# A change to a kernel

A Trainium2 kernel in raw Bass. Each change is traced through the code before it is run; then its result is given, and at the end why.

## The inputs

From the reference program:

~~~python
D_MODEL = 1024
BATCH = 1
SEQ = 512
DEPTH = 1
CHUNK = 64
Q_BLOCK = 128
MEM_LEN = 256
MIX_WIDTH = D_MODEL
FOX_WIDTH = MIX_WIDTH // 2
FOX_HEAD_DIM = 64
FOX_HEADS = FOX_WIDTH // FOX_HEAD_DIM
GLA_WIDTH = MIX_WIDTH - FOX_WIDTH
GLA_HEADS = 4
GLA_VALUE_DIM = GLA_WIDTH // GLA_HEADS
GLA_KEY_DIM = GLA_VALUE_DIM // 2
GLA_KEY_WIDTH = GLA_HEADS * GLA_KEY_DIM
GLA_GATE_RANK = 16
GLA_TAU = 16.0
XATTN_HEADS = 4
XATTN_HEAD_DIM = D_MODEL // XATTN_HEADS
D_FF = 4 * D_MODEL
EPS = 1e-6
IN_SIZES = (FOX_WIDTH, FOX_WIDTH, FOX_WIDTH, FOX_HEADS,
            GLA_KEY_WIDTH, GLA_KEY_WIDTH, GLA_WIDTH, GLA_GATE_RANK, GLA_WIDTH)
IN_WIDTH = sum(IN_SIZES)
HEAD_DIM = 64
DA_HEADS = 8
DA_V_DIM = 2 * HEAD_DIM
NSA_HEADS = 16
NSA_GROUPS = 2
NSA_HPG = NSA_HEADS // NSA_GROUPS
CMP_BLOCK = 32
CMP_STRIDE = 16
CMP_HIDDEN = 256
SLC_BLOCK = 64
SLC_TOPN = 16
WIN = 512
SLC_Q_BLOCK = 64
D_FF_2 = 2816
ROPE_THETA = 10000.0
NEG_INF = -1e30
FORCE_SCORE = 1e9
NSA_GATE_W = 3 * NSA_HEADS
def setup_inputs(seed=0):
    out = dict(first_inputs(seed))
    for name, value in second_inputs(seed + 1).items():
        if name != "x":
            out[name + "_2"] = value
    return out
def setup_inputs(seed=0):
    import zlib
    import numpy as np
    out = dict(_drawn_inputs(seed))
    spreads = {}
    factors = {'norm_mix_g': 2.891,
     'fox_b_f': 3.05,
     'fox_q_norm_g': 8.0,
     'fox_k_norm_g': 8.0,
     'gla_b_gate': 8.0,
     'gla_out_norm_g': 6.88,
     'norm_xattn_g': 8.0,
     'norm_mem_g': 8.0,
     'xattn_q_norm_g': 8.0,
     'xattn_k_norm_g': 8.0,
     'norm_mlp_g': 3.374,
     'ffn1_norm_2': 4.391,
     'mix_norm_2': 3.837,
     'da_head_norm_2': 35.056,
     'cmp_pos_2': 24.956,
     'ffn2_norm_2': 13.514}
    for name, (base, spread) in spreads.items():
        noise = np.random.default_rng([zlib.crc32(name.encode()), seed]).standard_normal(out[name].shape)
        drawn = base * np.exp(spread * noise) if base else spread * noise
        out[name] = __import__('jax').numpy.asarray(drawn.astype(out[name].dtype))
    for name, factor in factors.items():
        out[name] = (out[name] * factor).astype(out[name].dtype)
    return out
~~~

## The kernel

This version passes the check below. Parts that the changes do not touch are left out, as marked.

~~~python
from contextlib import ExitStack
import numpy as np
import concourse.bass as bass
from concourse import mybir
ALU = mybir.AluOpType
ACT = mybir.ActivationFunctionType
F32 = mybir.dt.float32
F32R = mybir.dt.float32r
AX = mybir.AxisListType
PART = 128
T, M, D = 512, 256, 1024
KT = D // PART
PC = 256
QT = T // PART
HALF = 64
D_FF, D_FF2 = 4096, 2816
CMP_L, CMP_S = 32, 16
NCMP = (T - CMP_L) // CMP_S + 1
# ... lines 19 to 31 left out
P0, at = {}, 0
# ... lines 33 to 36 left out
    P0[name_] = at
# ... lines 38 to 52 left out
NG, NG_XA, NG_NS = len(CAUSAL_GROUPS), 4, 2 + 2 * len(CAUSAL_GROUPS)
CKEY = 32
# ... lines 55 to 59 left out
FINIT = 4
F0 = {"fox": FINIT, "gla": FINIT + 4, "xa": FINIT + 8, "da": FINIT + 16, "ns": FINIT + 24, "end": FINIT + 32}
# ... lines 62 to 107 left out
CONSTS, CAT = constants()
N_ROW_LOADS = len(ROWS) + 2
def build(nc, d, out):
    ctx = ExitStack()
    with ctx:
        def sb(name, shape, dt=F32):
            return ctx.enter_context(nc.sbuf_tensor(name, shape, dt))
        def sem(name):
            return ctx.enter_context(nc.semaphore(name))
        h = sb("h", [PART, KT, T])
        xh = sb("xh", [PART, KT, T], F32R)
        xl = sb("xl", [PART, KT, T], F32R)
# ... lines 120 to 122 left out
        wh = sb("wh", [PART, 2, KT, PC], F32R)
        wl = sb("wl", [PART, 2, KT, PC], F32R)
        cst = sb("cst", [PART, CONSTS.shape[1]])
# ... lines 126 to 154 left out
        pl = [bank("lin0"), bank("lin1")]
        ps = [bank("score0"), bank("score1")]
        pt = [bank("turned0"), bank("turned1")]
        po = [bank("mix0"), bank("mix1")]
        def c_(name, n, rows=PART):
            return cst[0:rows, CAT[name]:CAT[name] + n]
        ident = c_("ident", PART)
# ... lines 162 to 165 left out
        ld_const, ld_rows, ld_x, ld_mem, ld_late = sem("ld_const"), sem("ld_rows"), sem("ld_x"), sem("ld_mem"), sem("ld_late")
        raw_in = [sem("raw_in0"), sem("raw_in1")]
        hi_done, conv_done = sem("hi_done"), sem("conv_done")
        lin_done = sem("lin_done")
        lin_freed = [sem("lin_freed0"), sem("lin_freed1")]
        st_t, st_c = sem("st_t"), sem("st_c")
        nm_sq, nm_ac, nm_mm, nm_std, nm_rs, nm_xn, nm_hi, nm_lo = (sem("nm_" + n) for n in ("sq", "ac", "mm", "std", "rs", "xn", "hi", "lo"))
        hn_mm, hn_std, hn_rs, hn_out = (sem("hn_" + n) for n in ("mm", "std", "rs", "out"))
        ls_a, ls_v = sem("ls_a"), sem("ls_v")
        at_st, at_ks = sem("at_st"), sem("at_ks")
        at_s, at_m, at_p, at_t, at_pt, at_o, at_r, at_cf, at_of = (sem("at_" + n) for n in ("s", "m", "p", "t", "pt", "o", "r", "cf", "of"))
        cs_a, cs_m, cs_s = sem("cs_a"), sem("cs_m"), sem("cs_s")
        fin_n, fin_ss, fin_std, fin_rs = sem("fin_n"), sem("fin_ss"), sem("fin_std"), sem("fin_rs")
        fin_t, fin_g, fin_hi, fin_read = sem("fin_t"), sem("fin_g"), sem("fin_hi"), sem("fin_read")
        rp_t, rp_a, rp_b = sem("rp_t"), sem("rp_a"), sem("rp_b")
        gl_g, gl_st, gl_v, gl_kt, gl_kn, gl_a, gl_at, gl_i, gl_s, gl_oi, gl_on, gl_sv, gl_hi = (
            sem("gl_" + n) for n in ("g", "st", "v", "kt", "kn", "a", "at", "i", "s", "oi", "on", "sv", "hi"))
        ml_u, ml_hi, ml_lo = sem("ml_u"), sem("ml_hi"), sem("ml_lo")
        lam_s, lam_p, lam_d = sem("lam_s"), sem("lam_p"), sem("lam_d")
# ... lines 185 to 190 stand in the diff
        out_t, out_c, out_d = sem("out_t"), sem("out_c"), sem("out_d")
        A = Arena()
        x_in, mem_in, rows_in, lp_in = A(QT, D), A(M // PART, D), A(PART), A(4, HALF)
        A = Arena()
        N_sq, N_xn, N_acc, N_rs = A(2, T), A(2, T), A(T), A(T)
        N_std = N_acc
        N_end = A.at
        F_out, O_nat = A(KT, T), A(QT, D)
        A = Arena()
        SM, PB, PTs = A(2, T), A(2, T), A(2, T)
        att_end = A.at
        A = Arena(att_end)
        X_on = A(2, QT, PART)
        X_q, X_k = A(4, T), A(4, T)
        X_qk, X_v = A(8, T), A(QT, FOX)
# ... lines 206 to 209 left out
        A = Arena()
# ... lines 211 to 213 left out
        G_qk, G_ke, G_v, G_r = A(4, T), A(2, T), A(QT, GLA_VW), A(4, T)
        G_qs, G_ks, G_es, G_vs = A(2, PART), A(2, PART), A(2, PART), A(GLA_VW)
        G_kn, G_at, G_S = A(2, PART), A(2, 2, HALF), A(2, PART)
        G_O = arena[:, 0:QT * GLA_VW].rearrange("p (t n) -> p t n", t=QT)
        assert A.at <= AW - KT * M
        G_lr = [x[0:16, KT - 1, :] for x in (ah, al)]
        A = Arena(att_end)
        C_on, C_q = A(2, QT, M), A(4, T)
# ... lines 222 to 226 left out
        A = Arena(N_end)
        E_t, E_u = A(2, T), A(2, T)
        A = Arena(att_end)
        D_on, D_q, D_k = A(2, QT, PART), A(4, T), A(2, T)
        D_raw, D_t = A(4, T), A(2, T)
        D_V, D_g = A(QT, PC), A(2, T)
        A = Arena(att_end)
        S_on, S_qr, S_q = A(2, QT, PART), A(2, T), A(4, T)
        S_mg = A(KT, T)
        S_kd = A(2, 2, T)
        S_v = A(2, QT, PART)
        S_gate = A(QT, 48)
        S_gs = A(QT, 12)
# ... lines 240 to 245 stand in the diff
        S_bf = SM
        S_kr = PTs
        S_kraw = PB
        B_h, B_l = ([x[:, 2 * a:2 * a + 2, :].rearrange("p a b -> p (a b)")[:, 0:16 * 2 * NCMP].rearrange("p (j g n) -> p j g n", j=16, g=2)
                     for a in range(2)] for x in (ah, al))
        def tiles(w):
            return w.rearrange("(q p) n -> p q n", p=PART)
        w_in, w_in2 = tiles(d["w_in"]), tiles(d["w_in_2"][0])
        w_out, w_out2 = tiles(d["w_out"]), tiles(d["w_out_2"][0])
        xwq, xwkv, xwo = tiles(d["xattn_wq"]), tiles(d["xattn_wkv"]), tiles(d["xattn_wo"])
# ... lines 256 to 261 left out
        def _(sp):
            sp.dma_start(cst[:], d["consts"]).then_inc(ld_const, 16)
# ... lines 264 to 287 left out
            def load(p, s, src):
                if not (isinstance(p, int) and p < 2):
                    sp.wait_ge(conv_done, p - 1)
                    sp.sem_inc(go_sp, 1)
                sp.dma_start(raw[:, s, 0:src.shape[1], 0:src.shape[2]], src).then_inc(raw_in[s], 16)
            def run(p0, n, w, col, rows=KT):
                if n <= 2:
                    for j in range(n):
                        load(p0 + j, (p0 + j) % 2, w[:, 0:rows, col + j * PC:col + (j + 1) * PC])
                    return
                with sp.Fori(0, n // 2) as i:
                    for j in range(2):
                        load(i * 2 + (p0 + j), (p0 + j) % 2, w[:, 0:rows, bass.ds(i * (2 * PC) + (col + j * PC), PC)])
# ... lines 301 to 311 left out
            run(P0["wout"], 4, w_out, 0)
# ... lines 313 to 363 left out
            sp.wait_ge(out_d, 16 * QT)
        @block.gpsimd
        def _(pool):
# ... lines 367 to 369 left out
            def cut(p, s):
                pool.wait_ge(raw_in[s], landed(p, s))
                if not (isinstance(p, int) and p < 2):
                    pool.wait_ge(lin_done, p * 2 - 2)
                nc.gpsimd.tensor_tensor(wh[:, s], raw[:, s], one, ALU.mult).then_inc(hi_done, 1)
                pool.wait_ge(hi_done, p + 1)
                nc.gpsimd.tensor_tensor(wl[:, s], raw[:, s], wh[:, s].bitcast(F32), ALU.subtract).then_inc(conv_done, 1)
# ... lines 377 to 390 left out
        def _(pe):
# ... lines 392 to 396 left out
            def product(o, w, x, first, last):
                nc.tensor.matmul(o, w[0], x[0], start=first, stop=False)
                nc.tensor.matmul(o, w[0], x[1], start=False, stop=False)
                return nc.tensor.matmul(o, w[1], x[0], start=False, stop=last)
            def begin(p, c):
                if not (isinstance(p, int) and p == 0):
                    pe.wait_ge(lin_freed[c], p)
            def panel_t(p, s, act, n=T, kt=KT, m=PART, each=None, paired=False):
                pe.wait_ge(conv_done, p + 1)
                if paired:
                    begin(p, 0)
                    begin(p, 1)
                    for k in range(kt):
                        each(k)
                        for c in range(2):
                            cols = slice(c * PART, (c + 1) * PART)
                            mm = product(pl[c][:, 0:n], (wh[:, s, k, cols], wl[:, s, k, cols]), (act[0][:, k, 0:n], act[1][:, k, 0:n]), k == 0, k == kt - 1)
                            if k == kt - 1:
                                mm.then_inc(lin_done, 1)
                    return
                for c in range(2):
                    begin(p, c)
                    mc = m if isinstance(m, int) else m[c]
                    for k in range(kt):
                        if each and c == 0:
                            each(k)
                        cols = slice(c * PART, c * PART + mc)
                        mm = product(pl[c][0:mc, 0:n], (wh[:, s, k, cols], wl[:, s, k, cols]),
                                     (act[0][:, k, 0:n], act[1][:, k, 0:n]), k == 0, k == kt - 1)
                    mm.then_inc(lin_done, 1)
            def panel_n(p, s, act, cols=(0, PC), tiles_=((0, 1), (2, 3)), only=None, between=None):
                pe.wait_ge(conv_done, p + 1)
                for c in range(2) if only is None else (only,):
                    if c and between:
                        between()
                    begin(p, c)
                    n = cols[1] - cols[0]
                    for j, t in enumerate(tiles_[c]):
                        for k in range(KT):
                            tok = slice(t * PART, (t + 1) * PART)
                            mm = product(pl[c][:, j * n:(j + 1) * n], (act[0][:, k, tok], act[1][:, k, tok]),
                                         (wh[:, s, k, cols[0]:cols[1]], wl[:, s, k, cols[0]:cols[1]]), k == 0, k == KT - 1)
                    mm.then_inc(lin_done, 1)
            X, Y = (xh, xl), (ah, al)
# ... lines 441 to 447 left out
            def groups(U, gs):
                n = len(gs)
                for s in range(n + 3):
                    if s < n:
                        pe.wait_ge(at_m, U + (s - 1))
                        for u in gs[s]:
                            for a, (q, k) in enumerate(u["qk"]):
                                mm = nc.tensor.matmul(ps[s % 2][:, u["col"]:u["col"] + u["nk"]], q, k, start=(a == 0), stop=(a == len(u["qk"]) - 1))
                        mm.then_inc(at_s, 1)
                    j = s - 2
                    if 0 <= j < n:
                        pe.wait_ge(at_p, U + (j + 1))
                        pe.wait_ge(at_pt, U + (j - 1))
                        for lo in range(0, width(gs[j]), PART):
                            mm = nc.tensor.transpose(pt[j % 2][:, lo:lo + PART], PB[:, j % 2, lo:lo + PART], ident)
                        mm.then_inc(at_t, 1)
                    j = s - 3
                    if j >= 0:
                        pe.wait_ge(at_pt, U + (j + 1))
                        pe.wait_ge(at_of, U + (j - 1))
                        for u in gs[j]:
                            for o, dv, los, v in u["pv"]:
                                for b, lo in enumerate(los):
                                    mm = nc.tensor.matmul(po[j % 2][:, o:o + dv], PTs[:, j % 2, lo:lo + PART], v[b], start=(b == 0), stop=(b == len(los) - 1))
                        mm.then_inc(at_o, 1)
# ... lines 473 to 484 left out
            def turn_back(F, src, at=0):
                f = at % 2
                pe.wait_ge(fin_read, F - 1)
                for t in range(QT):
                    mm = nc.tensor.transpose(pt[f][:, t * PART:(t + 1) * PART], src[:, t, :], ident)
                mm.then_inc(fin_t, 1)
            pe.wait_ge(ld_const, 16)
            pe.wait_ge(ld_rows, 16 * N_ROW_LOADS)
            nc.tensor.transpose(pt[0][:, 0:NROWS], rows_in[0:NROWS, :], cst[0:NROWS, CAT["ident"]:CAT["ident"] + NROWS]).then_inc(st_t, 1)
            pe.wait_ge(ld_x, 16)
            for g in range(1, 17):
# ... lines 496 to 502 left out
                for t in range(src.shape[1]):
                    mm = nc.tensor.transpose(pt[g % 2][:, t * PART:(t + 1) * PART], src[:, t, k * PART:(k + 1) * PART], ident)
                mm.then_inc(st_t, 1)
            def head_sums(j, tile_sq, lhs):
                if j >= 2:
                    pe.wait_ge(hn_std, j - 1)
                for a, sq in enumerate(tile_sq):
                    mm = nc.tensor.matmul(po[j % 2][:, 0:sq.shape[-1]], lhs, sq, start=(a == 0), stop=(a == len(tile_sq) - 1))
                mm.then_inc(hn_mm, 1)
# ... lines 512 to 517 left out
            for p in range(P0["fqk"], P0["fv"]):
                panel_t(p, p % 2, X)
                if p > P0["fqk"]:
                    fox_sums(p - 1)
            for p in range(P0["fv"], P0["fv"] + 2):
                panel_n(p, p % 2, X)
# ... lines 524 to 526 left out
            nc.tensor.matmul(ps[0][:, 0:1], cst[0:1, CAT["ones"]:CAT["ones"] + PART], lam[0:1, 2:3], start=True, stop=True).then_inc(lam_p, 1)
            pe.wait_ge(lam_d, 1)
            with pe.Fori(0, 2) as i:
                pe.wait_ge(at_st, i + (A0["fox"] + 1))
                pe.wait_ge(at_ks, i + (A0["fox"] + 1))
                pe.wait_ge(fin_read, i * 2 + F0["fox"])
# ... lines 533 to 536 left out
                for pr in range(2):
                    turn_back(i * 2 + (F0["fox"] + pr), X_on[:, pr], pr)
            pe.wait_ge(fin_read, F0["gla"])
# ... lines 540 to 542 left out
            for a in range(2):
                for n in range(2):
                    mm = nc.tensor.matmul(po[a][:, :], gate2[0:16, a * PART:(a + 1) * PART], G_lr[n].bitcast(F32), start=(n == 0), stop=(n == 1))
                mm.then_inc(gl_g, 1)
            for j in range(2):
                panel_t(p + j, (p + j) % 2, X)
            for j in range(2):
                panel_n(P0["gv"] + j, (P0["gv"] + j) % 2, X)
            for j in range(2):
                panel_t(P0["gr"] + j, (P0["gr"] + j) % 2, X)
            with pe.Fori(0, QT) as i:
                pe.wait_ge(gl_st, i + 1)
                pe.sem_inc(go_pe, 1)
                for a in range(2):
                    mm = nc.tensor.transpose(pt[0][:, a * PART:(a + 1) * PART], G_es[:, a, :], ident)
                mm.then_inc(gl_kt, 1)
                for c in range(2):
                    for hd in range(4):
# ... lines 561 to 563 left out
                        mm = nc.tensor.matmul(ps[b][tk, a * HALF:(a + 1) * HALF], G_ks[r, a, tk], G_qs[r, a, tk], start=True, stop=True)
                mm.then_inc(gl_a, 1)
# ... lines 566 to 569 left out
                for c in range(2):
# ... lines 571 to 574 left out
                        a, b = hd // 2, hd % 2
                        r = slice(b * HALF, (b + 1) * HALF)
                        nc.tensor.matmul(po[b][tk, a * PART:(a + 1) * PART], G_qs[r, a, tk], G_S[r, a, :], start=True, stop=True)
                    for hd in range(4):
                        a, b = hd // 2, hd % 2
                        nc.tensor.matmul(pt[c][tk, hd * PART:(hd + 1) * PART], G_at[tk, b, a, :], G_vs[tk, hd * PART:(hd + 1) * PART], start=True, stop=True)
                    for hd in range(4):
                        a, b = hd // 2, hd % 2
                        r = slice(b * HALF, (b + 1) * HALF)
                        mm = nc.tensor.matmul(ps[c][r, 256 + a * PART:256 + (a + 1) * PART], G_kn[tk, a, r], G_vs[tk, hd * PART:(hd + 1) * PART], start=True, stop=True)
                    mm.then_inc(gl_i, 1)
# ... lines 586 to 594 stand in the diff
                for c in range(2):
                    pe.wait_ge(lin_freed[c], p + 1)
                head_sums(j, [C_sq[:, c, 0:n] for c in range(2)], ones)
            for j in range(4):
                p = P0["xk"] + j
                panel_t(p, p % 2, Y, n=M, each=normed("mem"), paired=j == 0)
                if j == 0:
                    mean("xattn")
                if j == 1:
                    pe.wait_ge(nm_std, NORM["xattn"] + 1)
                if j:
                    pair_sums(p - 1, 8 + j - 1, M)
            for j in range(4):
                p = P0["xq"] + j
                panel_t(p, p % 2, X, each=normed("xattn"), paired=j == 0)
# ... lines 610 to 613 left out
            for j in range(4):
                p = P0["xv"] + j
                panel_n(p, p % 2, Y, tiles_=((0,), (1,)))
                if j == 0:
                    pair_sums(p - 1, 12 + 3, T)
            with pe.Fori(0, 2) as i:
                pe.wait_ge(at_st, i + (A0["xa"] + 1))
                pe.wait_ge(fin_read, i * 4 + F0["xa"])
                U = i * NG_XA + U0["xa"]
                gs = []
                for hd in range(2):
                    for t0 in (0, 2):
                        gs.append([dict(qk=[(C_q[:, 2 * hd + a, (t0 + n) * PART:(t0 + n + 1) * PART],
                                             C_K[:, bass.ds(i * 4 + (2 * hd + a), 1), :].rearrange("p a n -> p (a n)")) for a in range(2)],
                                        col=n * M, nk=M, pv=[(n * M, M, [n * M, n * M + PART], [C_V[:, b, bass.ds(i * (2 * M) + hd * M, M)] for b in range(2)])])
                                   for n in range(2)])
                groups(U, gs)
# ... lines 631 to 639 stand in the diff
                    panel_t(r * 8 + (P0["mlp"] + j), (P0["mlp"] + j) % 2, X, each=normed("mlp"), paired=j == 0)
                for j in range(4):
                    panel_t(r * 8 + (P0["mlp"] + 4 + j), (P0["mlp"] + j) % 2, Y,
                            each=(lambda k: pe.wait_ge(ml_lo, r * 8 + (MLP0["mlp"] + k + 1))) if j == 0 else None)
            def ffn(name):
                mean(name)
                p0, m0 = P0[name], MLP0[name]
                with pe.Fori(0, 2) as r:
                    for j in range(8):
                        panel_t(r * 12 + (p0 + j), (p0 + j) % 2, X, each=normed(name), paired=j == 0)
                    for j in range(4):
                        panel_t(r * 12 + (p0 + 8 + j), (p0 + j) % 2, Y,
                                each=(lambda k: pe.wait_ge(ml_lo, r * 8 + (m0 + k + 1))) if j == 0 else None)
                for j in range(6):
                    panel_t(p0 + 24 + j, (p0 + j) % 2, X)
                for j in range(4):
                    panel_t(p0 + 30 + j, (p0 + j) % 2, Y, kt=6, each=(lambda k: pe.wait_ge(ml_lo, m0 + 16 + k + 1)) if j == 0 else None)
# ... lines 657 to 660 left out
            with pe.Fori(0, 2) as r:
                for e in range(2):
                    p = r * 6 + (P0["da"] + 3 * e)
                    sl = (P0["da"] + 3 * e) % 2
                    it = r * 2 + e
                    U = it * NG + U0["da"]
                    panel_t(p, sl, X, each=normed("mix2"), paired=e == 0)
                    if e:
                        pe.wait_ge(fin_rs, it + 1)
                        for pr in range(2):
                            turn_back(it * 2 + (F0["da"] - 2 + pr), D_on[:, pr], pr)
                    panel_t(p + 1, 1 - sl, X)
                    for c in range(2):
                        pe.wait_ge(lin_freed[c], p + 1)
                        rotate(ps[c], D_raw[:, c, :])
# ... lines 676 to 679 left out
                    panel_n(p + 2, sl, X, between=rotate_keys)
                    pe.wait_ge(at_st, it + (A0["da"] + 1))
                    for c in range(2):
                        pe.wait_ge(lin_freed[c], p + 3)
                    pe.wait_ge(fin_read, it * 2 + F0["da"])
                    groups(U, causal_groups(lambda pr, a, tok: D_q[:, 2 * pr + a, tok], lambda pr, a, nk: D_k[:, pr, 0:nk],
                                            lambda pr, a, b: D_V[:, b, pr * PART:(pr + 1) * PART], PART))
                pe.wait_ge(fin_rs, it + 2)
                for pr in range(2):
                    turn_back(it * 2 + (F0["da"] + pr), D_on[:, pr], pr)
            def alternate(p0, outputs):
                with pe.Fori(0, 4) as i:
                    panel_t(i * 2 + p0, p0 % 2, X)
                    pe.wait_ge(fin_read, outputs)
                    panel_t(i * 2 + (p0 + 1), (p0 + 1) % 2, Y)
            alternate(P0["mda"], F0["ns"])
# ... lines 696 to 712 stand in the diff
                    pe.wait_ge(conv_done, q + 1)
                    for c in range(2):
                        if part == 0:
                            begin(q, c)
                        if part == 0 and c == 0:
                            pe.wait_ge(cb_lo, 2 * a + 2)
                        for k in range(KT):
                            j = part * KT + k
                            cols = slice(c * PART, (c + 1) * PART)
                            mm = product(pl[c][:, 0:2 * NCMP], (wh[:, q % 2, k, cols], wl[:, q % 2, k, cols]),
                                         (B_h[a][:, j].rearrange("p g n -> p (g n)"), B_l[a][:, j].rearrange("p g n -> p (g n)")), j == 0, j == 15)
                        mm.then_inc(lin_done, 1)
# ... lines 725 to 728 left out
            for c in range(2):
                mm = nc.tensor.matmul(po[0][:, 0:2 * NCMP], S_w2k[:, c, :], S_h1[:, 0, c, :], start=(c == 0), stop=(c == 1))
            mm.then_inc(cb_o, 1)
            for g in range(2):
                for c in range(2):
                    mm = nc.tensor.matmul(po[1][0:NCMP, g * HALF:(g + 1) * HALF], S_h1[:, 1, c, g * NCMP:(g + 1) * NCMP], S_w2v[:, c, :],
                                          start=(c == 0), stop=(c == 1))
            mm.then_inc(cb_o, 1)
            pe.wait_ge(cb_k, 2)
            with pe.Fori(0, 2) as g:
                kv = bass.ds(g, 1)
                for e in range(2):
# ... lines 741 to 743 left out
                    panel_t(p, (P0["nq"] + e) % 2, X)
                    if e:
                        pe.wait_ge(at_of, U)
                        for pr in range(2):
                            turn_back(it * 2 + (F0["ns"] - 2 + pr), S_on[:, pr], pr)
# ... lines 749 to 751 left out
                    pe.wait_ge(fin_read, it * 2 + F0["ns"])
                    pe.wait_ge(at_st, it + (A0["ns"] + 1))
                    gs = []
                    for pr in range(2):
                        gs.append([dict(qk=[(S_qr[:, pr, t * PART:(t + 1) * PART], S_kc[:, kv, :].rearrange("p a n -> p (a n)"))], col=t * 2 * CKEY, nk=2 * CKEY,
                                        pv=[(t // 2 * PC, PC, [t // 2 * PART], [S_vc[:, kv].rearrange("p a n d -> p (a n d)")])] if t % 2 else [])
                                   for t in range(QT)])
                    for br in range(2):
                        gs += causal_groups(lambda pr, a, tok: S_q[:, 2 * pr + a, tok], lambda pr, a, nk: S_kd[:, br, kv, 0:nk].rearrange("p a n -> p (a n)"),
                                            lambda pr, a, b: S_v[:, br, b, bass.ds(g * HALF, HALF)], HALF)
                    groups(U, gs)
                pe.wait_ge(at_of, U + NG_NS)
                for pr in range(2):
                    turn_back(it * 2 + (F0["ns"] + pr), S_on[:, pr], pr)
            alternate(P0["mnsa"], F0["end"])
            for j in range(4):
                panel_t(P0["wout2"] + j, (P0["wout2"] + j) % 2, Y, each=lambda k: pe.wait_ge(mg_lo, k + 1), paired=j == 0)
# ... lines 769 to 771 left out
            for g in range(2 * QT):
# ... lines 773 to 775 left out
                for f in range(4):
                    mm = nc.tensor.transpose(pt[g % 2][:, f * PART:(f + 1) * PART], F_out[:, f0 + f, t * PART:(t + 1) * PART], ident)
                mm.then_inc(out_t, 1)
        @block.scalar
        def _(act):
# ... lines 781 to 784 left out
            def tile(p, c):
                act.wait_ge(lin_done, p * 2 + (c + 1))
            def dyn(buf, e):
                return buf[:, bass.ds(e, 1), :].rearrange("p a n -> p (a n)")
            def evac(p, c, dst, func=ACT.Copy, rows=PART, n=T, **kw):
                tile(p, c)
                nc.scalar.activation(dst, pl[c][0:rows, 0:n], func, **kw).then_inc(lin_freed[c], 1)
# ... lines 792 to 803 left out
            def norm_high(name, dst, n=T, after=None, ks=range(KT)):
                if after:
                    act.wait_ge(lin_done, 2 * after)
                for k in ks:
                    act.wait_ge(nm_xn, 8 * NORM[name] + k + 1)
                    nc.scalar.activation(dst[:, k, 0:n], N_xn[:, k % 2, 0:n], ACT.Copy).then_inc(nm_hi, 1)
# ... lines 810 to 816 left out
            def groups(U, gs):
                n = len(gs)
                for s in range(n + 2):
                    if s < n:
# ... lines 821 to 825 left out
                        for m, nk in enumerate(nks):
                            cols = slice(col, col + nk)
# ... lines 828 to 835 left out
                    if j >= 0:
# ... lines 837 to 840 left out
                        nc.scalar.activation(PTs[:, j % 2, 0:w], pt[j % 2][:, 0:w], ACT.Copy).then_inc(at_pt, 1)
# ... lines 842 to 847 left out
            def finish(F, dst, at=0):
                act.wait_ge(fin_t, F + 1)
                act.sem_inc(go_act, 1)
                nc.scalar.activation(dst, pt[at % 2][:, :], ACT.Copy).then_inc(fin_hi, 1)
            act.wait_ge(st_t, 1)
            nc.scalar.activation(gT[:], pt[0][:, 0:NROWS], ACT.Copy).then_inc(st_c, 1)
            for g in range(1, 17):
# ... lines 855 to 859 left out
                nc.scalar.activation(dst, pt[g % 2][:, 0:n], ACT.Copy).then_inc(st_c, 1)
# ... lines 861 to 872 left out
            nc.scalar.activation(G_lr[0], pl[1][0:16, :], ACT.Copy).then_inc(gl_hi, 1)
# ... lines 874 to 879 left out
            for p in range(P0["fqk"], P0["fv"] + 2):
                for c in range(2):
                    tile(p, c)
                    if p < P0["fv"]:
# ... lines 884 to 887 left out
                        nc.scalar.activation(H_sq[:, c, :], pl[c][:, :], ACT.Square).then_inc(lin_freed[c], 1)
                    else:
                        j = p - P0["fv"]
                        nc.scalar.activation(X_v[:, 2 * c:2 * c + 2, j * PC:(j + 1) * PC], pl[c][:, :].rearrange("p (a n) -> p a n", a=2),
                                             ACT.Copy).then_inc(lin_freed[c], 1)
# ... lines 893 to 927 left out
            for j in range(2):
                for c in range(2):
                    p = P0["gv"] + j
                    tile(p, c)
                    nc.scalar.activation(G_v[:, 2 * c:2 * c + 2, j * PC:(j + 1) * PC], pl[c][:, :].rearrange("p (a n) -> p a n", a=2),
                                         ACT.Copy).then_inc(lin_freed[c], 1)
# ... lines 934 to 936 left out
            with act.Fori(0, QT) as i:
                act.wait_ge(gl_i, i * 2 + 2)
                act.sem_inc(go_act, 1)
                nc.scalar.activation(G_vs, dyn(G_v, i), ACT.Copy).then_inc(gl_v, 1)
                act.wait_ge(gl_i, i * 2 + 4)
                act.sem_inc(go_act, 1)
                for c in range(2):
                    rows = slice(c * HALF, (c + 1) * HALF)
                    op = nc.scalar.activation(dyn(G_O[rows], i), pt[c][rows, :], ACT.Copy)
                op.then_inc(gl_on, 1)
            act.wait_ge(gl_oi, QT)
# ... lines 948 to 953 left out
            for hd in range(4):
                act.wait_ge(fin_g, hd + 1)
                nc.scalar.activation(ah[:, 4 + hd, :], G_r[:, hd, :], ACT.Copy).then_inc(fin_hi, 1)
            squares("mem", memT, lambda k: act.wait_ge(fin_read, F0["gla"] + 4), n=M)
# ... lines 958 to 961 left out
            def evac_pair(p, j, dst, n):
                for c in range(2):
# ... lines 964 to 967 left out
                    nc.scalar.activation(C_sq[:, c, 0:n], pl[c][:, 0:n], ACT.Square).then_inc(lin_freed[c], 1)
# ... lines 969 to 986 left out
                groups(i * NG_XA + U0["xa"], [([M, M], -1.0, 2 * n) for n in range(NG_XA)])
# ... lines 988 to 990 left out
            with act.Fori(0, D_FF // D) as r:
                for j in range(4):
                    for c in range(2):
# ... lines 994 to 998 left out
                        nc.scalar.activation(E_t[:, c, :], pl[c][:, :], ACT.Relu).then_inc(lin_freed[c], 1)
                        act.wait_ge(ml_u, m + 1)
                        nc.scalar.activation(ah[:, k, :], E_u[:, c, :], ACT.Copy).then_inc(ml_hi, 1)
            def gated(p, m, j):
                for c in range(2):
# ... lines 1004 to 1006 left out
                    nc.scalar.activation(E_t[:, c, :], pl[c][:, :], ACT.Silu).then_inc(lin_freed[c], 1)
                for c in range(2):
                    act.wait_ge(lin_freed[c], p + 2)
                    act.sem_inc(go_act, 1)
                    nc.scalar.activation(ah[:, 2 * j + c, :], E_u[:, c, :], ACT.Copy).then_inc(ml_hi, 1)
# ... lines 1012 to 1021 left out
            def da_parts(it):
                for pr in range(2):
                    act.wait_ge(fin_g, it * 2 + (4 + pr + 1))
                    act.sem_inc(go_act, 1)
                    nc.scalar.activation(dyn(ah, it * 2 + pr), D_g[:, pr, :], ACT.Copy).then_inc(fin_hi, 1)
            with act.Fori(0, 2) as r:
                for e in range(2):
                    p = r * 6 + (P0["da"] + 3 * e)
                    it = r * 2 + e
                    for c in range(2):
                        act.wait_ge(at_st, it + A0["da"])
                        evac(p, c, D_raw[:, c, :])
                    if e:
                        da_parts(r * 2)
                    for c in range(2):
                        evac(p + 1, c, D_raw[:, 2 + c, :])
                    act.wait_ge(at_o, it * NG + U0["da"])
                    for c in range(2):
                        tile(p + 2, c)
                        act.sem_inc(go_act, 1)
                        nc.scalar.activation(D_V[:, 2 * c:2 * c + 2, :], pl[c][:, :].rearrange("p (a n) -> p a n", a=2), ACT.Copy).then_inc(lin_freed[c], 1)
                    groups(it * NG + U0["da"], causal_groups())
                    act.wait_ge(at_of, it * NG + (U0["da"] + NG))
                    act.sem_inc(go_act, 1)
                    for pr in range(2):
                        for t in range(QT):
                            op = nc.scalar.activation(D_g[:, pr, t * PART:(t + 1) * PART], D_on[:, pr, t, :], ACT.Square,
                                                      accum_out=hss[:, QT * pr + t:QT * pr + t + 1])
# ... lines 1050 to 1053 left out
            def gates(p0):
                with act.Fori(0, 4) as i:
                    for c in range(2):
# ... lines 1057 to 1059 left out
                        nc.scalar.activation(S_sg[:, c, :], pl[c][:, :], ACT.Sigmoid).then_inc(lin_freed[c], 1)
            gates(P0["mda"])
            p = P0["kv"]
            for a in range(2):
                tile(p, a)
                for g in range(2):
                    r = slice(g * HALF, (g + 1) * HALF)
                    nc.scalar.activation(S_x2[0:HALF, 2 * a + g, :], pl[a][r, :], ACT.Copy)
                    op = nc.scalar.activation(S_x2[HALF:PART, 2 * a + g, 0:T - 1], pl[a][r, 1:T], ACT.Copy)
                op.then_inc(lin_freed[a], 1)
            for j in range(4):
                act.wait_ge(cb_f, j + 1)
# ... lines 1072 to 1083 stand in the diff
                    act.sem_inc(lin_freed[c], 1)
                    nc.scalar.activation(S_h1[:, a, c, :], pl[c][:, 0:2 * NCMP], ACT.Gelu_apprx_tanh).then_inc(lin_freed[c], 1)
            act.wait_ge(cb_o, 1)
            act.wait_ge(zero_s, 3)
            for a in range(2):
                half = slice(a * HALF, (a + 1) * HALF)
                op = nc.scalar.activation(S_kc[half, :, a * CKEY:a * CKEY + NCMP], po[0][half, 0:2 * NCMP].rearrange("p (g n) -> p g n", g=2), ACT.Copy)
            op.then_inc(cb_k, 1)
            act.wait_ge(cb_o, 2)
            for n in range(4):
                op = nc.scalar.activation(S_vc[n * CKEY:n * CKEY + NCMP, :, n, :], po[1][0:NCMP, 0:2 * HALF].rearrange("p (g n) -> p g n", g=2), ACT.Copy)
            op.then_inc(cb_k, 1)
            def ns_parts(it):
                for pr in range(2):
                    finish(it * 2 + (F0["ns"] + pr), dyn(ah, it * 2 + pr), pr)
            with act.Fori(0, 2) as g:
                for e in range(2):
# ... lines 1101 to 1103 left out
                    for c in range(2):
                        evac(it + P0["nq"], c, S_qr[:, c, :])
                    if e:
                        ns_parts(g * 2)
                    groups(it * NG_NS + U0["ns"], [([QT * 2 * CKEY], float(HALF) ** -0.5, None)] * 2 + causal_groups(0) + causal_groups(16))
                ns_parts(g * 2 + 1)
            gates(P0["mnsa"])
            act.wait_ge(lin_done, 2 * P0["wout2"])
            for k in range(KT):
                act.wait_ge(mg_t, 2 + k + 1)
                nc.scalar.activation(ah[:, k, :], S_mg[:, k, :], ACT.Copy).then_inc(mg_hi, 1)
            ffn("ffn2", P0["wout2"])
            norm("final", after(P0["ffn2"] + 30), dst=None)
            for g in range(2 * QT):
                act.wait_ge(out_t, g + 1)
                nc.scalar.activation(O_nat[:, g // 2, (g % 2) * 512:(g % 2 + 1) * 512], pt[g % 2][:, :], ACT.Copy).then_inc(out_c, 1)
        @block.vector
        def _(dve):
# ... lines 1122 to 1125 left out
            dve.sem_inc(fin_read, FINIT)
# ... lines 1127 to 1132 left out
            def tile(p, c):
                dve.wait_ge(lin_done, p * 2 + (c + 1))
# ... lines 1135 to 1144 left out
            def norm(name, gain, src=h, n=T, dst=(xh, xl)):
# ... lines 1146 to 1173 left out
            def add(p, c, hk, scale):
                tile(p, c)
                if scale == 1.0:
                    nc.vector.tensor_tensor(hk, pl[c][:, :], hk, ALU.add).then_inc(lin_freed[c], 1)
                else:
                    nc.vector.scalar_tensor_tensor(hk, pl[c][:, :], scale, hk, ALU.mult, ALU.add).then_inc(lin_freed[c], 1)
            def groups(U, gs, out, coefs=None):
                n = len(gs)
                for s in range(n + 3):
# ... lines 1183 to 1188 left out
                    if 0 <= j < n and "cmp" in gs[j]:
                        nc.vector.tensor_reduce(rsum[:, gs[j]["at"][0]:gs[j]["at"][1]], PB[:, j % 2, 0:gs[j]["w"]].rearrange("p (u k) -> p u k", k=CKEY),
                                                AX.X, ALU.add).then_inc(cs_s, 1)
# ... lines 1192 to 1261 left out
            nc.vector.tensor_copy(lam[:, 3:4], ps[0][:, 0:1]).then_inc(lam_d, 1)
            dve.wait_ge(hn_out, 8)
            with dve.Fori(0, 2) as i:
                dve.wait_ge(at_s, i * NG + U0["fox"])
                dve.sem_inc(go_dve, 1)
                for n in range(4):
# ... lines 1268 to 1270 left out
                    rows = slice(HALF, HALF + 8)
# ... lines 1272 to 1305 left out
            for c in range(2):
                dve.wait_ge(lin_freed[c], P0["wout"])
            with dve.Fori(0, QT) as i:
# ... lines 1309 to 1316 left out
                nc.vector.tensor_copy(G_kn.rearrange("p a n -> p (a n)"), pt[0][:, 0:2 * PART]).then_inc(gl_kn, 1)
# ... lines 1318 to 1341 left out
            nc.vector.tensor_tensor(on, on, hinv[:].unsqueeze(2).to_broadcast([PART, 4 * QT, PART]), ALU.mult).then_inc(fin_rs, 1)
            for hd in range(4):
                dve.wait_ge(fin_t, F0["gla"] + hd + 1)
                nc.vector.scalar_tensor_tensor(G_r[:, hd, :], pt[hd % 2][:, :], gcol("gla_out_norm_g", hd), G_r[:, hd, :], ALU.mult, ALU.mult).then_inc(fin_g, 1)
                dve.wait_ge(fin_hi, F0["gla"] + hd + 1)
# ... lines 1347 to 1364 left out
            with dve.Fori(0, 2) as i:
                dve.wait_ge(at_s, i * NG_XA + U0["xa"])
# ... lines 1367 to 1374 left out
                groups(i * NG_XA + U0["xa"], gs, out_xa)
# ... lines 1376 to 1395 left out
            def gated(p, m, j):
                for c in range(2):
# ... lines 1398 to 1401 left out
                    nc.vector.tensor_tensor(E_u[:, c, :], pl[c][:, :], E_t[:, c, :], ALU.mult).then_inc(lin_freed[c], 1)
# ... lines 1403 to 1419 left out
            def da_parts(it):
                for pr in range(2):
                    dve.wait_ge(fin_t, it * 2 + (F0["da"] + pr + 1))
                    dve.sem_inc(go_dve, 1)
                    gain = gT[:, bass.ds(it * 2 + (ROWS["da_head_norm_2"] + pr), 1)]
                    nc.vector.tensor_scalar(D_g[:, pr, :], pt[pr][:, :], gain, 1.0 - LAM_INIT, ALU.mult, ALU.mult).then_inc(fin_g, 1)
                for pr in range(2):
                    dve.wait_ge(fin_hi, it * 2 + (F0["da"] + pr + 1))
                    low(dyn(al, it * 2 + pr), D_g[:, pr, :], dyn(ah, it * 2 + pr), fin_read)
            def da_rope(it, which, src, rot, add):
                for c in range(2):
                    dve.wait_ge(rp_t, it * 4 + (R0["da"] + 2 * which + c + 1))
# ... lines 1432 to 1434 left out
                for c in range(2):
                    dve.wait_ge(rp_a, it * 4 + (RA0["da"] + 2 * which + c + 1))
# ... lines 1437 to 1440 left out
            with dve.Fori(0, 2) as r:
                for e in range(2):
# ... lines 1443 to 1450 left out
                    da_rope(it, 0, D_raw[:, 0:2], ps, add_q).then_inc(rp_b, 1)
# ... lines 1452 to 1460 left out
                    def out_da(j):
                        a = CAUSAL_GROUPS[j][0][1]
                        if a:
                            dve.wait_ge(at_of, U + j)
                            dve.wait_ge(at_cf, it * (NG // 2) + (CF0["da"] + j // 2 + 1))
# ... lines 1466 to 1480 left out
                    nc.vector.tensor_tensor(on, on, hinv[:, 0:8].unsqueeze(2).to_broadcast([PART, 2 * QT, PART]), ALU.mult).then_inc(fin_rs, 1)
                da_parts(r * 2 + 1)
            def merge(p0, adds):
                with dve.Fori(0, 4) as i:
                    for c in range(2):
# ... lines 1486 to 1492 left out
                        nc.vector.tensor_tensor(SM[:, c, :] if adds else mg, pl[c][:, :], S_sg[:, c, :], ALU.mult).then_inc(lin_freed[c], 1)
# ... lines 1494 to 1511 left out
            for br in range(2):
                dve.wait_ge(lin_freed[0], p + 2 + br)
                nc.vector.tensor_tensor(S_kr[:, br, :], S_kraw[:, br, :], cos, ALU.mult)
                dve.wait_ge(rp_t, R0["kv"] + br + 1)
                op = nc.vector.tensor_tensor(parts[br], po[br][:, :], sin, ALU.mult)
            op.then_inc(rp_a, 1)
            dve.wait_ge(rp_a, RA0["kv"] + 1)
            for br in range(2):
                op = nc.vector.tensor_tensor(S_kr[:, br, :], S_kr[:, br, :], parts[br], ALU.add)
            op.then_inc(rp_b, 1)
            dve.wait_ge(rp_b, 4 + 1)
            for br in range(2):
                for g in range(2):
# ... lines 1525 to 1532 stand in the diff
            dve.wait_ge(zero_s, 3)
            dve.wait_ge(cb_lo, 4)
            nc.vector.memset(S_q, 0.0).then_inc(zero_s, 1)
            dve.wait_ge(zero_s, 4)
            dve.wait_ge(cb_k, 2)
            cmpm = c_("cmpmask", QT * 2 * CKEY)
            def ns_parts(it):
                for pr in range(2):
                    finish(it * 2 + (F0["ns"] + pr), dyn(ah, it * 2 + pr), dyn(al, it * 2 + pr), pr)
            with dve.Fori(0, 2) as g:
                for e in range(2):
# ... lines 1544 to 1558 left out
                    nc.vector.tensor_copy(S_gs, S_gate[:, :, bass.ds(g * 24 + 12 * e, 12)]).then_inc(at_st, 1)
                    dve.wait_ge(at_st, it + (A0["ns"] + 1))
                    dve.sem_inc(go_dve, 1)
                    def cmp_scores(s):
                        w, n = QT * 2 * CKEY, it * 2 + s
                        sm = SM[:, s % 2, 0:w]
                        tiles_ = sm.rearrange("p (u k) -> p u k", k=CKEY)
                        top = negm[:, 32 + 8 * s:40 + 8 * s]
                        nc.vector.tensor_tensor(sm, ps[s % 2][:, 0:w], cmpm, ALU.add).then_inc(cs_a, 1)
                        dve.wait_ge(cs_a, n + 1)
                        dve.sem_inc(go_dve, 1)
                        nc.vector.tensor_reduce(top, tiles_, AX.X, ALU.max).then_inc(cs_m, 1)
                        dve.wait_ge(cs_m, n + 1)
                        dve.sem_inc(go_dve, 1)
                        nc.vector.tensor_tensor(tiles_, tiles_, top.unsqueeze(2).to_broadcast([PART, 2 * QT, CKEY]), ALU.subtract).then_inc(at_m, 1)
                    gs = [dict(scores=cmp_scores, cmp=it * 2 + pr, at=(32 + 8 * pr, 40 + 8 * pr), w=QT * 2 * CKEY) for pr in range(2)]
                    gs += causal_groups(0) + causal_groups(16)
                    def coef_ns(j):
# ... lines 1577 to 1580 left out
                        else:
                            br = 1 + (j - 2) // NG
                            for m, (pr, a, t, _) in enumerate(CAUSAL_GROUPS[(j - 2) % NG]):
                                col = 6 * pr + 3 * a + br
                                op = nc.vector.tensor_tensor(coef[:, lo + m:lo + m + 1], rinv[:, lo + m:lo + m + 1], S_gs[:, t, col:col + 1], ALU.mult)
                        op.then_inc(at_cf, 1)
                    def out_ns(j):
                        lo, hi = gs[j]["at"]
                        dve.wait_ge(at_cf, it * NG_NS + (CF0["ns"] + j + 1))
                        if j < 2:
                            dve.sem_inc(go_dve, 1)
                            op = nc.vector.tensor_tensor(S_on[:, j].rearrange("p t (a d) -> p (t a) d", d=HALF), po[j % 2][:, :].rearrange("p (u d) -> p u d", d=HALF),
                                                         coef[:, lo:hi].unsqueeze(2).to_broadcast([PART, 2 * QT, HALF]), ALU.mult)
                        else:
                            dve.wait_ge(at_of, U + j)
                            dve.sem_inc(go_dve, 1)
                            for m, (pr, a, t, _) in enumerate(CAUSAL_GROUPS[(j - 2) % NG]):
                                o = S_on[:, pr, t, a * HALF:(a + 1) * HALF]
# ... lines 1599 to 1627 left out
~~~

## The check

Each version is built for the chip and then run in the instruction-level simulator with its race detector on. The run must end, and the outputs must be finite and agree with the reference within bounds. A version can fail by a data race, a semaphore race, a deadlock, NaN or inf, wrong values, a read of memory that it has not written, or a refusal by the build. The simulator fills memory that was never written with NaN and refuses most reads of bytes that still belong to an earlier tile. The race detector takes semaphore waits and drains, with what follows from them, as order. Queue order serves between TensorE's matmuls and transposes, except in the row-tile case below; on another engine it does not order a compute instruction's write after an earlier compute instruction's read, whatever the distance. It also counts as data races, when nothing orders them, two engines on one PSUM bank and 32-partition quadrant, reads included; two matmuls from different row tiles of one tiling mode into one bank and quadrant; and two Pool instructions in which different Q7 cores both read or both write the same 16 partitions, the cores being counted from each operand's start partition. A wait on an engine's compute instruction covers its earlier compute instructions. Most reads of SBUF or PSUM bytes last written under another tensor's name are refused, padding included.

## Change 1, to the kernel above

~~~diff
--- before.py
+++ after.py
@@ -185,6 +185,7 @@
         mg_sg, mg_t, mg_hi, mg_lo = sem("mg_sg"), sem("mg_t"), sem("mg_hi"), sem("mg_lo")
         cb_f, cb_hi, cb_lo, cb_o, cb_k = (sem("cb_" + n) for n in ("f", "hi", "lo", "o", "k"))
         kd = sem("kd")
+        vt_t, vt_c = sem("vt_t"), sem("vt_c")
         raw_zero = sem("raw_zero")
         go_sp, go_pool, go_pe, go_act, go_dve = sem("go_sp"), sem("go_pool"), sem("go_pe"), sem("go_act"), sem("go_dve")
         zero_s = sem("zero_s")
@@ -240,6 +241,8 @@
         S_kc, S_vc = A(2, 2 * CKEY), A(2, 4, HALF)
         S_w2k, S_w2v = A(2, PART), A(2, HALF)
         S_h1 = A(2, 2, 2 * NCMP)
+        S_gT = A(T)
+        S_vT = S_on.rearrange("p a t n -> p a (t n)")
         assert A.at <= AW, A.at
         S_sg = PB
         S_x2 = S_q
@@ -586,9 +589,8 @@
             pe.wait_ge(fin_rs, 1)
             for hd in range(4):
                 turn_back(F0["gla"] + hd, G_O[:, :, hd * PART:(hd + 1) * PART], hd)
-            pe.wait_ge(fin_read, F0["gla"] + 4)
             for j in range(4):
-                panel_t(P0["wout"] + j, (P0["wout"] + j) % 2, Y)
+                panel_t(P0["wout"] + j, (P0["wout"] + j) % 2, Y, each=lambda k: pe.wait_ge(fin_read, F0["gla"] + max(k - 3, 0)), paired=j == 0)
                 if j == 0:
                     mean("mem", M)
             def pair_sums(p, j, n):
@@ -631,9 +633,8 @@
                 pe.wait_ge(at_of, U + NG_XA)
                 for f in range(4):
                     turn_back(i * 4 + (F0["xa"] + f), C_on[:, f // 2, :, (f % 2) * PART:(f % 2 + 1) * PART], f)
-            pe.wait_ge(fin_read, F0["da"])
             for j in range(4):
-                panel_t(P0["xo"] + j, (P0["xo"] + j) % 2, Y)
+                panel_t(P0["xo"] + j, (P0["xo"] + j) % 2, Y, each=lambda k: pe.wait_ge(fin_read, F0["xa"] + k + 1), paired=j == 0)
             mean("mlp")
             with pe.Fori(0, D_FF // D) as r:
                 for j in range(4):
@@ -696,17 +697,25 @@
             p = P0["kv"]
             panel_t(p, p % 2, X)
             for br in range(2):
-                q = p + 1 + br
-                pe.wait_ge(conv_done, q + 1)
-                begin(q, 0)
-                for k in range(KT):
-                    mm = product(pl[0][:, :], (wh[:, q % 2, k, 0:PART], wl[:, q % 2, k, 0:PART]), (xh[:, k, :], xl[:, k, :]), k == 0, k == KT - 1)
-                mm.then_inc(lin_done, 1)
-                panel_n(q, q % 2, X, cols=(PART, 2 * PART), tiles_=(None, (0, 1, 2, 3)), only=1)
-            panel_n(p + 3, (p + 3) % 2, X, cols=(0, 48))
+                panel_t(p + 1 + br, (p + 1 + br) % 2, X)
+            q = p + 3
+            pe.wait_ge(conv_done, q + 1)
+            begin(q, 0)
+            for k in range(KT):
+                mm = product(pl[0][0:48, :], (wh[:, q % 2, k, 0:48], wl[:, q % 2, k, 0:48]), (xh[:, k, :], xl[:, k, :]), k == 0, k == KT - 1)
+            mm.then_inc(lin_done, 2)
+            for br in range(2):
+                pe.wait_ge(lin_freed[1], p + 2 + br)
+                for t in range(QT):
+                    mm = nc.tensor.transpose(pt[br][:, t * PART:(t + 1) * PART], S_vT[:, br, t * PART:(t + 1) * PART], ident)
+                mm.then_inc(vt_t, 1)
             for br in range(2):
                 pe.wait_ge(lin_freed[0], p + 2 + br)
                 rotate(po[br], S_kraw[:, br, :])
+            pe.wait_ge(lin_freed[0], p + 4)
+            for t in range(QT):
+                mm = nc.tensor.transpose(ps[0][:, t * 48:(t + 1) * 48], S_gT[0:48, t * PART:(t + 1) * PART], cst[0:48, CAT["ident"]:CAT["ident"] + 48])
+            mm.then_inc(vt_t, 1)
             for a in range(2):
                 for part in range(2):
                     q = P0["cmp"] + 2 * a + part
@@ -1072,12 +1081,14 @@
                 nc.scalar.activation(B_h[j // 2][:, :, j % 2, :], S_bf[:, j % 2, 0:16 * NCMP].rearrange("p (j n) -> p j n", j=16), ACT.Copy).then_inc(cb_hi, 1)
             for br in range(2):
                 evac(p + 1 + br, 0, S_kraw[:, br, :])
-                tile(p + 1 + br, 1)
-                nc.scalar.activation(S_v[:, br], pl[1][:, :].rearrange("p (a n) -> p a n", a=QT), ACT.Copy).then_inc(lin_freed[1], 1)
-            for c in range(2):
-                tile(p + 3, c)
-                nc.scalar.activation(S_gate[:, 2 * c:2 * c + 2, :], pl[c][:, 0:96].rearrange("p (a n) -> p a n", a=2),
-                                     ACT.Sigmoid).then_inc(lin_freed[c], 1)
+                evac(p + 1 + br, 1, S_vT[:, br, :])
+            evac(p + 3, 0, S_gT[0:48, :], ACT.Sigmoid, rows=48)
+            for br in range(2):
+                act.wait_ge(vt_t, br + 1)
+                nc.scalar.activation(S_v[:, br].rearrange("p a n -> p (a n)"), pt[br][:, :], ACT.Copy).then_inc(vt_c, 1)
+            act.sem_inc(lin_freed[1], 1)
+            act.wait_ge(vt_t, 3)
+            nc.scalar.activation(S_gate.rearrange("p a n -> p (a n)"), ps[0][:, 0:QT * 48], ACT.Copy).then_inc(vt_c, 1)
             for a in range(2):
                 for c in range(2):
                     tile(P0["cmp"] + 2 * a + 1, c)
@@ -1525,8 +1536,7 @@
                     for a in range(2):
                         op = nc.vector.tensor_copy(S_kd[a * HALF:(a + 1) * HALF, br, g, :], S_kr[g * HALF:(g + 1) * HALF, br, :])
             op.then_inc(kd, 1)
-            for c in range(2):
-                dve.wait_ge(lin_freed[c], p + 4)
+            dve.wait_ge(vt_c, 3)
             nc.vector.tensor_scalar(S_gate[:, 0, 0:48:3], S_gate[:, 0, 0:48:3], c_("cmpany", 1), None, ALU.mult)
             nc.vector.memset(S_kc, 0.0)
             nc.vector.memset(S_vc, 0.0).then_inc(zero_s, 2)
~~~

### Trace

1. The diff, hunk by hunk.
- Semaphores: adds `vt_t`, `vt_c`.
- Arena: adds `S_gT = A(T)`, and `S_vT`, a view of `S_on` as [128, 2, 512].
- PE, `wout`: drops `wait_ge(fin_read, F0["gla"] + 4)`; adds a per-k wait `F0["gla"] + max(k - 3, 0)`, paired at j == 0; reads `ah`/`al`, banks `pl[0]`, `pl[1]`.
- PE, `xo`: drops `wait_ge(fin_read, F0["da"])`; adds a per-k wait `F0["xa"] + k + 1`.
- PE, `kv`: panels p+1, p+2 become `panel_t`; panel p+3 becomes one 48-row product with `lin_done` += 2; new transposes into `pt[0]`, `pt[1]`, `ps[0]`, counted on `vt_t`.
- ACT: evacuates into `S_vT` and `S_gT`; copies `pt[br]` to `S_v` and `ps[0]` to `S_gate`, counted on `vt_c`; adds a bare `sem_inc(lin_freed[1], 1)`.
- DVE: `wait_ge(vt_c, 3)` replaces the two `lin_freed[c] >= p + 4` waits.

2. `wout` waits. F0: fox 4, gla 8, xa 12, da 20, ns 28, end 36. The wait value by k: k = 0..3 gives 8; k = 4 gives 9; k = 5, 10; k = 6, 11; k = 7, 12. The fox phase writes tiles 0..3 and takes `fin_read` from 4 to 8 (`pe.wait_ge(fin_read, F0["gla"])` stands before the GLA work). ACT writes `ah[:, 4 + hd, :]` for hd = 0..3, so tile 4+hd is complete at 8 + hd + 1. Does k = 4 wait for enough? It needs hd = 0, value 9: it waits for 9. k = 7 needs 12, the old constant. The DVE increments after `dve.wait_ge(fin_hi, F0["gla"] + hd + 1)` are left out; `da_parts` shows the pattern, `low(..., fin_read)` after the `fin_hi` wait, one per tile. The counts agree. For j = 1..3 the same `each` runs at c == 0 with values already met.

3. What else did the removed `wout` wait hold back? In the paired branch, `begin(p, 0)` and `begin(p, 1)` precede all matmuls, so both `pl` banks are freed. Each bank has its own group with `first` at k == 0, so interleaving c does not mix written-bits. `lin_done` gets c = 0 then c = 1 at k = 7: two increments, order unchanged. `mean("mem", M)` follows panel j = 0, so it still comes after the k = 7 wait for 12. `G_lr` is tile 7 of `ah`/`al`, read only after that same wait. Nothing is uncovered.

4. `xo` waits. Values 13 (k = 0), 16 (k = 3), 20 (k = 7); 20 equals `F0["da"]`. `turn_back(i * 4 + (F0["xa"] + f), ...)` numbers finish i*4+f, complete at 12 + i*4 + f + 1. The lines naming the destination tile are left out; with tile index i*4+f the wait is exact. `mean("mlp")` follows all four panels as before.

5. `kv` panels, p = `P0["kv"]`. `panel_t(p+1)`: `begin(p+1, c)` waits `lin_freed[c] >= p+1`, given by ACT's `op.then_inc(lin_freed[a], 1)`. ACT then runs `evac(p+1, 0)`, `evac(p+1, 1)` (both counts p+2), then p+2 (both p+3). Panel p+3: `begin(q, 0)` waits `lin_freed[0] >= p+3`; `lin_done` jumps from 2p+6 to 2p+8. `evac(p+3, 0)` waits 2(p+3)+1 = 2p+7, met by the jump; `cut` of panel p+5 waits 2(p+5)−2 = 2p+8. One increment meets each, so no ambiguity arises on `lin_done`. Weights `0:48` as lhsT and output `pl[0][0:48, :]` are legal shapes.

6. `S_vT` bytes. They alias `S_on`, last used in this layout region by the DA phase (`D_on` at the same offset), whose final `turn_back` reads on PE precede the matmuls that `evac` waits on through `lin_done`. All views are slices of one `arena` tensor. ACT writes all 512 columns per br before PE reads, under `pe.wait_ge(lin_freed[1], p + 2 + br)`. Later DVE writes of `S_on` come after `vt_c >= 3`, which follows `vt_t >= 3`. The transposes give [token, t, feature], matching the old `S_v` layout. `S_gT` grows the arena by 2 KiB per partition; `AW` is left out, so the `assert` cannot be summed.

7. The waits on `lin_freed[1]` against the bare increment. ACT's increments are: E1 from `evac(p+1, 1)` to p+2, E2 from `evac(p+2, 1)` to p+3, and S from `act.sem_inc(lin_freed[1], 1)` to p+4. Can S land before E2, so that PE's wait for p+3 is met by S? S stands after `act.wait_ge(vt_t, 2)` in ACT's stream. `vt_t` reaches 2 only after PE passed `wait_ge(lin_freed[1], p + 3)` for br = 1, which E2 alone could meet at that time. So S follows E2 through waits. The next waiter is `begin(q, c)` with q = `P0["cmp"]`, value p+4 given the old `p + 4` count; only S meets it. What must that wait protect? The read of `pl[1]` by `evac(p+2, 1)`, complete at E2. The Trainium skill, page "PSUM — Partial Sum Buffer", warns that a sequencer increment is no completion signal; S may fire while the `pt[1]` copy runs, but `pl[1]` does not depend on that copy.

8. Banks `pt[0]`, `pt[1]`. Earlier readers: DVE `da_parts` reads of `pt[pr]`, which precede `fin_read` = 28; PE waited for that in `alternate(P0["mda"], F0["ns"])`. ACT copies `pt[0]` after `vt_t >= 1` while PE writes `pt[1]`, another bank. Next PE write to `pt` is in the NSA `groups`, after `pe.wait_ge(cb_k, 2)`; `cb_k` comes from later ACT instructions, and a wait on those covers the earlier copies.

9. Bank `ps[0]`. The gate transposes wait `lin_freed[0] >= p+4`, given by the sigmoid `evac`. Input `S_gT[0:48, 128 columns]`, identity 48×48, output columns 0:48, 48:96, 96:144, 144:192, fp32. ACT reads 0:192, all written, after `vt_t >= 3`. Do these transposes collide with another row tile? They run alone in `ps[0]`; the neighbours `rotate` write `po[br]`. Earlier readers of `ps[0]` are DVE score reads of the DA phase, covered by `fin_read` = 28. The next write is again behind `cb_k >= 2`. Sigmoid before the transpose is elementwise, so `S_gate` holds the same values.

10. Deadlock? ACT waits on `vt_t` 1, 2, 3 need only ACT's earlier evacuations, plus whatever `rotate` waits on; its body is left out. The compression panels wait on S and `cb_lo`, neither behind later PE work. DVE's `vt_c >= 3` comes from ACT copies with no DVE dependency after `cb_f`.

11. DVE hunk. `vt_c` increments come from three ACT activations; the third writes `S_gate`, so the `cmpany` multiply follows it. The memsets of `S_kc`, `S_vc` keep at least the old cover, as the third copy is later than both old increments.

12. No printed line yields a fault. The riskiest new access is the compression matmul into `pl[1]` released by the bare `sem_inc(lin_freed[1], 1)`, closed by `act.wait_ge(vt_t, br + 1)` at br = 1. The remaining risks are a semaphore-race report on that increment and the unseen arena limit. The forecast is a pass.

Verdict before the run: it passes the check (chance of passing: 72 in 100).

### Result

The version passed the check.

## Why change 1 passed

A near version failed with a semaphore race:

~~~text
SemaphoreRace: PE (I-6460) waits for semaphore $111 lin_freed1 >= 122, which can be met by Activation (I-10839) (incremented it to 122) and also by Activation (I-10840) (incremented it to 123): on hardware the wait may pass after either.
~~~

From that version to this one:

~~~diff
--- before.py
+++ after.py
@@ -1083,9 +1083,9 @@
                 evac(p + 1 + br, 0, S_kraw[:, br, :])
                 evac(p + 1 + br, 1, S_vT[:, br, :])
-            act.sem_inc(lin_freed[1], 1)
             evac(p + 3, 0, S_gT[0:48, :], ACT.Sigmoid, rows=48)
             for br in range(2):
                 act.wait_ge(vt_t, br + 1)
                 nc.scalar.activation(S_v[:, br].rearrange("p a n -> p (a n)"), pt[br][:, :], ACT.Copy).then_inc(vt_c, 1)
+            act.sem_inc(lin_freed[1], 1)
             act.wait_ge(vt_t, 3)
             nc.scalar.activation(S_gate.rearrange("p a n -> p (a n)"), ps[0][:, 0:QT * 48], ACT.Copy).then_inc(vt_c, 1)
~~~

The weakest place is `lin_freed[1]`. Panel p+3 now writes only `pl[0]`, so ACT owes `lin_freed[1]` an increment with no evacuation behind it: the bare `act.sem_inc(lin_freed[1], 1)`. The rule behind the message: an increment that a wait does not count, and that could stand in for one that it counts, must be ordered after that wait or after the increments that the wait counts.

In the near version the bare increment stood directly after `evac(p + 2, 1, S_vT[:, br, :])`. The Trainium skill, page "PSUM — Partial Sum Buffer", says a sequencer instruction waits only for earlier instructions to be dispatched, not completed. The increment could therefore land while that evacuation was still reading `pl[1]` and writing `S_vT`.

The message gives two Activation increments, to 122 and 123, from consecutive ids I-10839 and I-10840; the bare increment is the only line that moves, and in the near version it directly follows that evacuation, so these are the evacuation and the bare increment. I-6460 is then `pe.wait_ge(lin_freed[1], p + 2 + br)` at br = 1, with p+3 = 122. Passing early would transpose an unfinished `S_vT[:, 1]`; that effect is not run.

Here the increment follows `act.wait_ge(vt_t, br + 1)` at br = 1. `vt_t` reaches 2 only after PE has passed its wait for p+3, which only the evacuation could meet by then. Only the bare increment then gives p+4. The simulator pass settles nothing about the chip.

The trace in hindsight. Step 7 decided it: it asked whether the bare increment could meet PE's wait for p+3 and closed it with `act.wait_ge(vt_t, br + 1)` at br = 1, the ordering the near version lacked. One clause of step 3 is false: `G_lr` is "read only after that same wait". PE reads it in the `gate2` matmuls, after `pe.wait_ge(fin_read, F0["gla"])`, value 8, not 12. Steps 2 and 4 rested on left-out `fin_read` increments and tile indices, step 7 on `P0["cmp"]` = p+4, step 10 on the body of `rotate`. The pass settles the `AW` assert and the semaphore-race doubt for the simulator.

To carry over. When a change adds a bare `sem_inc` to keep a counting semaphore in step, list every wait on that semaphore up to the new value. Check that the increment stands behind a wait that can pass only after the preceding `then_inc` has landed, or only after the waits meant for that `then_inc` have been met, or behind an explicit drain that follows that `then_inc`.
